# A change to a kernel

A Trainium2 kernel in Tile for eight cores. Each change is traced through the code before it is run; then its result is given, and at the end why.

## The inputs

From the reference program:

~~~python
D_MODEL = 2048
BATCH = 1
SEQ = 512
DEPTH = 1
D_MIX = D_MODEL
CHUNK = 128
SGU_GROUPS = 8
SGU_DIM = (D_MIX // 2) // SGU_GROUPS
SGU_WIDTH = SGU_GROUPS * SGU_DIM
HEAD_DIM = 64
N_Q_HEADS = (D_MIX // 2) // HEAD_DIM
N_KV_HEADS = 2
WINDOW = 128
ATTN_WIDTH = N_Q_HEADS * HEAD_DIM
KV_WIDTH = N_KV_HEADS * HEAD_DIM
IN_WIDTH = 2 * SGU_WIDTH + ATTN_WIDTH + 2 * KV_WIDTH
PEER_HEADS = 8
N_KEYS = 128
N_EXPERTS = N_KEYS * N_KEYS
PEER_TOPK = 16
D_QUERY = 256
EXPERT_BLOCK = 128
EPS = 1e-6
kernel_name = "hybrid_gmlp_swa_sink_peer_block"
_first_inputs = setup_float32
_narrow_inputs = setup_float32
_drawn_inputs = setup_float32
def setup_float32(seed: int = 0) -> dict:
    key = jax.random.key(0)
    ks = jax.random.split(key, 16)
    L = DEPTH
    def nrm(k, shape, scale):
        return jax.random.normal(k, shape, jnp.float32) * scale
    return {
        "x": nrm(ks[0], (BATCH, SEQ, D_MODEL), 1.0),
        "norm1_g": 1.0 + nrm(ks[1], (L, D_MODEL), 0.01),
        "w_in": nrm(ks[2], (L, D_MODEL, IN_WIDTH), D_MODEL ** -0.5),
        "sgu_ln_g": 1.0 + nrm(ks[3], (L, SGU_GROUPS, SGU_DIM), 0.01),
        "sgu_ln_b": nrm(ks[4], (L, SGU_GROUPS, SGU_DIM), 0.01),
        "w_spatial": nrm(ks[5], (L, SGU_GROUPS, CHUNK, CHUNK), CHUNK ** -0.5),
        "b_spatial": 1.0 + nrm(ks[6], (L, SGU_GROUPS, CHUNK), 0.01),
        "attn_sinks": nrm(ks[7], (L, N_Q_HEADS), 0.5),
        "w_out": nrm(ks[8], (L, D_MIX, D_MODEL), D_MIX ** -0.5),
        "norm2_g": 1.0 + nrm(ks[9], (L, D_MODEL), 0.01),
        "w_query": nrm(ks[10], (L, D_MODEL, PEER_HEADS * D_QUERY), D_MODEL ** -0.5),
        "sub_keys": nrm(ks[11], (L, 2, N_KEYS, D_QUERY // 2), (D_QUERY // 2) ** -0.5),
        "expert_down": nrm(ks[12], (L, N_EXPERTS, D_MODEL), D_MODEL ** -0.5),
        "expert_up": nrm(ks[13], (L, N_EXPERTS, D_MODEL), PEER_HEADS ** -0.5),
        "norm_f_g": 1.0 + nrm(ks[14], (D_MODEL,), 0.01),
    }
def setup_float32(seed=0):
    import zlib
    import numpy as np
    out = dict(_first_inputs(seed))
    spreads = {}
    factors = {}
    for name, (base, spread) in spreads.items():
        noise = np.random.default_rng([zlib.crc32(name.encode()), seed]).standard_normal(out[name].shape)
        drawn = base * np.exp(spread * noise) if base else spread * noise
        out[name] = __import__('jax').numpy.asarray(drawn.astype(out[name].dtype))
    for name, factor in factors.items():
        out[name] = (out[name] * factor).astype(out[name].dtype)
    return out
def setup_float32(seed=0):
    out = dict(_narrow_inputs(seed))
    wider = {'norm1_g': 4.32,
     'sgu_ln_g': 7.29,
     'sgu_ln_b': 7.58,
     'b_spatial': 5.83,
     'attn_sinks': 11.51,
     'norm2_g': 3.79,
     'norm_f_g': 6.27}
    for name, times in wider.items():
        mean = out[name].mean()
        out[name] = (mean + times * (out[name] - mean)).astype(out[name].dtype)
    return out
def setup_float32(seed=0):
    import zlib
    import numpy as np
    out = dict(_drawn_inputs(seed))
    spreads = {}
    factors = {}
    for name, (base, spread) in spreads.items():
        noise = np.random.default_rng([zlib.crc32(name.encode()), seed]).standard_normal(out[name].shape)
        drawn = base * np.exp(spread * noise) if base else spread * noise
        out[name] = __import__('jax').numpy.asarray(drawn.astype(out[name].dtype))
    for name, factor in factors.items():
        out[name] = (out[name] * factor).astype(out[name].dtype)
    return out
def setup_inputs():
    return {k: jnp.asarray(v).astype(jnp.bfloat16) for k, v in setup_float32(0).items()}
~~~

## The kernel

This version passes the check below. Parts that the changes do not touch are left out, as marked.

~~~python
from contextlib import ExitStack
import concourse.bass as bass
import concourse.tile as tile
from concourse import mybir
BF = mybir.dt.bfloat16
F32 = mybir.dt.float32
U32 = mybir.dt.uint32
ALU = mybir.AluOpType
ACTF = mybir.ActivationFunctionType
AX = mybir.AxisListType
ALL = ("core_a", "core_b", "hbm")
GROUPS = [list(range(8))]
EPS = 1e-6
NEG = -1e30
MARK = -3e38
ON_PE = (0, 1)
def input_shard_spec():
    return {
        "sgu_ln_g": (None, ALL, None),
        "sgu_ln_b": (None, ALL, None),
        "w_spatial": (None, ALL, None, None),
        "b_spatial": (None, ALL, None),
# ... lines 23 to 29 left out
def kernel(tc, ins, outs):
# ... lines 31 to 40 left out
    with es:
# ... lines 42 to 44 left out
        P = es.enter_context(tc.sbuf_pool(name="persist", bufs=1))
        PS = es.enter_context(tc.psum_pool(name="ps", bufs=1))
        def pg(shape=(128, 512), dt=F32, name="pg"):
            return PS.tile(list(shape), dt, name=name, tag="g", bufs=4)
        def pt(shape=(128, 1024), dt=BF, name="pt"):
            return PS.tile(list(shape), dt, name=name, tag="t", bufs=2)
        def pd(shape=(128, 1024), dt=BF, name="pd"):
            return PS.tile(list(shape), dt, name=name, tag="d", bufs=2)
        ident = P.tile([128, 128], BF, name="ident")
        blk1 = P.tile([128, 128], BF, name="blk1")
        half = P.tile([128, 1], F32, name="half")
        dT = [P.tile([128, 16, 128], BF, name=f"dT{i}") for i in range(16)]
        h2T = P.tile([128, 2, 8, 2, 256], BF, name="h2T")
        x2 = P.tile([128, 4, 256], BF, name="x2")
        gf = P.tile([128, 256], BF, name="gf")
        skT = P.tile([128, 2, 128], BF, name="skT")
        qTr = P.tile([128, 2, 512], BF, name="qTr")
        rbc2 = P.tile([128, 512], BF, name="rbc2")
        xt = P.tile([128, 4, 256], BF, name="xt")
        xr = P.tile([128, 2, 512], BF, name="xr")
        p1 = ExitStack()
        A = p1.enter_context(tc.sbuf_pool(name="p1", bufs=1))
        gsm = A.tile([16, 128], BF, name="gsm")
        wsp = A.tile([128, 128], BF, name="wsp")
        g2s = A.tile([1, 256], BF, name="g2s")
        bsp = A.tile([1, 128], BF, name="bsp")
        snk = A.tile([128, 2], BF, name="snk")
        lng = A.tile([128, 2, 128], BF, name="lng")
        sk = A.tile([128, 2, 128], BF, name="sk")
        wo = A.tile([128, 16, 256], BF, name="wo")
        xo = A.tile([128, 4, 256], BF, name="xo")
        wq = A.tile([128, 16, 256], BF, name="wq")
        dns = []
        dn_pool = []
        def load_dn():
            i = len(dns)
            if 3 <= i < 5:
                dn = dn_pool[0].tile([128, 2048], BF, name=f"dnx{i}")
            else:
                dn = P.tile([128, 2048], BF, name="dn", tag="dn", bufs=3)
            src = down_d[128 * i:128 * (i + 1), :]
            if i in ON_PE:
                nc.sync.dma_start(out=dn[:], in_=src)
            else:
                for e in range(4):
                    nc.sync.dma_start(out=dn[:, 512 * e:512 * (e + 1)],
                                      in_=src[32 * e:32 * (e + 1)].rearrange("a (g c) -> g a c", g=4))
            dns.append(dn)
        def dp_pe(i, hf):
            tp = pd(name="dp")
            v = dns[i][:].rearrange("e (p k) -> e k p", k=16)
            for k in range(8):
                nc.tensor.transpose(tp[:, 128 * k:128 * (k + 1)], v[:, 8 * hf + k], ident[:])
            return i, hf, tp
        def dp_ev(st, eng="a"):
            i, hf, tp = st
            dst = dT[i][:, 8 * hf:8 * hf + 8, :].rearrange("p k e -> p (k e)")
            if eng == "a":
                nc.scalar.copy(dst, tp[:])
            else:
                nc.vector.tensor_copy(dst, tp[:])
        def dpv(i, hf):
            v = dns[i][:].rearrange("p (e b k) -> p k e b", e=4, k=16)
            nc.vector.transpose(dT[i][:, 8 * hf:8 * hf + 8, :].rearrange("p k (e a) -> p k e a", e=4),
                                v[:, 8 * hf:8 * hf + 8])
        onef = A.tile([128, 128], F32, name="onef")
        oneb = A.tile([128, 128], BF, name="oneb")
        identf = A.tile([128, 128], F32, name="identf")
        mask = A.tile([128, 2, 256], BF, name="mask")
        kz = [A.tile([128, 512], BF, name=f"kz{h}") for h in range(2)]
        io_p = A.tile([128, 128], mybir.dt.int32, name="io_p")
        io_f = A.tile([128, 128], F32, name="io_f")
        g1T = A.tile([128, 16], F32, name="g1T")
        ss = A.tile([128, 4], F32, name="ss")
        rstd = A.tile([128, 4], F32, name="rstd")
        dg = A.tile([128, 4, 128], F32, name="dg")
        rbc1 = A.tile([128, 512], F32, name="rbc1")
        g2T = A.tile([128, 2], F32, name="g2T")
        wspT = A.tile([128, 128], BF, name="wspT")
        snf = A.tile([128, 2], F32, name="snf")
        vk = A.tile([128, 4, 192], BF, name="vk")
        vg = A.tile([128, 4, 128], BF, name="vg")
        qT = A.tile([128, 512], BF, name="qT")
        ut = A.tile([128, 512], BF, name="ut")
        uT = A.tile([128, 512], BF, name="uT")
        mx = A.tile([128, 2, 2, 2], F32, name="mx")
        nmx = A.tile([128, 2, 2, 2], F32, name="nmx")
        esk = A.tile([128, 2, 2, 2], F32, name="esk")
        den = A.tile([128, 2, 2, 2], F32, name="den")
        bst = A.tile([128, 4, 6], F32, name="bst")
        mv = A.tile([128, 4, 2], F32, name="mv")
        rs = A.tile([128, 4], F32, name="rs")
        vn = A.tile([128, 4, 128], BF, name="vn")
        aT = A.tile([128, 512], BF, name="aT")
        at = A.tile([128, 512], BF, name="at")
        gT = A.tile([128, 1], F32, name="gT")
        Cb = A.tile([128, 128], F32, name="Cb")
        rstd8 = A.tile([128, 4], F32, name="rstd8")
        p0 = ExitStack()
        A0 = p0.enter_context(tc.sbuf_pool(name="p0", bufs=1))
        xs = [A0.tile([128, 2048], BF, name="xs", tag="xs", bufs=4) for _ in range(4)]
        CH = ((0, 4), (4, 8), (8, 16))
        wi = [A0.tile([128, b - a, 512], BF, name=f"wi{a}") for a, b in CH]
        junk = A0.tile([128, 2048], BF, name="junk")
        xT = A0.tile([128, 16, 512], BF, name="xT")
        w_v = w_in.rearrange("(k p) c -> p k c", p=128)
        nc.scalar.dma_start(out=gsm[:], in_=ins["norm1_g"][0].rearrange("(k p) -> k p", p=128))
        def load_x(T):
            nc.sync.dma_start(out=xs[T][:], in_=x[128 * T:128 * (T + 1), :])
# ... lines 154 to 172 left out
        zero = A.tile([128, 512], BF, name="zero")
# ... lines 174 to 198 left out
        gfl = ins["norm_f_g"].rearrange("(c n) -> c n", c=8).unsqueeze(1).to_broadcast([8, 16, 256])
        def rsqrt(dst, src, scale):
            nc.gpsimd.tensor_scalar(out=dst, in0=src, scalar1=scale, scalar2=EPS, op0=ALU.mult, op1=ALU.add)
            nc.gpsimd.tensor_tensor(out=dst, in0=dst, in1=half[:, 0:1].to_broadcast([128, dst.shape[-1]]), op=ALU.pow)
        def keep_warm(n, warm=None):
            if warm is None:
                warm = pd((128, 512), F32, name="warm")
            for _ in range(n):
                nc.tensor.matmul(warm[:], zero[:, 0:128], zero[:], start=True, stop=True)
# ... lines 208 to 211 left out
        def xpose(T):
            for hf in range(2):
                tp = pt() if hf == 0 else pd()
                for k in range(8):
                    kk = hf * 8 + k
                    nc.tensor.transpose(tp[:, 128 * k:128 * (k + 1)], xs[T][:, 128 * kk:128 * (kk + 1)], ident[:])
                dst = xT[:, hf * 8:hf * 8 + 8, 128 * T:128 * (T + 1)]
                src = tp[:].rearrange("p (k t) -> p k t", k=8)
                if hf == 0:
                    nc.vector.tensor_copy(dst, src)
                else:
                    nc.scalar.copy(dst, src)
        def sumsq(T):
            nc.scalar.activation(out=junk[:], in_=xs[T][:], func=ACTF.Square, accum_out=ss[:, T:T + 1])
        def gain(c, k0=None, k1=None):
            for kk in range(k0 or CH[c][0], k1 or CH[c][1]):
                w = wi[c][:, kk - CH[c][0], :]
                nc.vector.tensor_scalar(out=w, in0=w, scalar1=g1T[:, kk:kk + 1], scalar2=None, op0=ALU.mult)
# ... lines 230 to 233 left out
        def proj(c, p, k0=0, k1=4):
            cs = slice(256 * p, 256 * p + 256)
            for k in range(k0, k1):
                kk = 4 * c + k
                wk_ = wi[min(c, 2)][:, kk - CH[min(c, 2)][0], :]
                wvk = wk_.rearrange("p (m z c) -> p m z c", m=2, z=2)
                for b in range(2):
                    T = 2 * p + b
                    nc.tensor.matmul(zn[p][:, b, :], xT[:, kk, 128 * T:128 * (T + 1)], wvk[:, :, 1, :],
                                     start=(kk == 0 and b == 0), stop=(kk == 15 and b == 1))
                nc.tensor.matmul(qu[p][:, 0, :], wk_[:, 256:384], xT[:, kk, cs], start=(kk == 0), stop=False)
                nc.tensor.matmul(qu[p][:, 1, :], wk_[:, 0:128], xT[:, kk, cs], start=False, stop=(kk == 15))
        xpose(0)
        xpose(1)
        sumsq(0)
        sumsq(1)
        gain(0)
        proj(0, 0)
        xpose(2)
        xpose(3)
        sumsq(2)
        sumsq(3)
        gain(1)
        proj(0, 1)
        proj(1, 0)
        proj(1, 1)
        gain(2, 8, 12)
        rsqrt(rstd[:], ss[:], 1.0 / 2048)
        nc.gpsimd.tensor_scalar(out=rstd8[:], in0=rstd[:], scalar1=0.125, scalar2=0.0, op0=ALU.mult, op1=ALU.add)
        nc.vector.tensor_tensor(out=dg[:], in0=identf[:].unsqueeze(1).to_broadcast([128, 4, 128]),
                                in1=rstd[:].unsqueeze(2).to_broadcast([128, 4, 128]), op=ALU.mult)
        gain(2, 12, 16)
        rbp = pt((128, 512), F32, name="rbp")
        nc.tensor.matmul(rbp[:], onef[:], dg[:].rearrange("p a b -> p (a b)"), start=True, stop=True)
        nc.scalar.copy(rbc1[:], rbp[:])
        proj(2, 0)
        smq = pt(name="smq")
        for d in range(2):
            nc.tensor.transpose(smq[:, 2 * d:2 * d + 1], g2s[:].rearrange("o (p d) -> o d p", d=2)[:, d], ident[0:1, 0:1])
        nc.tensor.transpose(smq[:, 4:5], lng[0:1, 0, :], ident[0:1, 0:1])
        nc.tensor.transpose(smq[:, 128:256], wsp[:], ident[:])
        nc.tensor.transpose(smq[:, 256:384], sk[:, 0, :], ident[:])
        nc.tensor.transpose(smq[:, 384:512], sk[:, 1, :], ident[:])
        nc.vector.tensor_copy(g2T[:], smq[:, 0:4:2])
        nc.vector.tensor_copy(gT[:], smq[:, 4:5])
        nc.vector.tensor_copy(wspT[:], smq[:, 128:256])
        nc.vector.tensor_copy(skT[:].rearrange("p a b -> p (a b)"), smq[:, 256:512])
        nc.vector.tensor_scalar(out=snf[:], in0=snk[:], scalar1=8.0, scalar2=None, op0=ALU.mult)
        proj(3, 0)
        def z_keys(p):
            for T in (2 * p, 2 * p + 1):
                nc.vector.tensor_scalar(out=vk[:, T, 64:192].rearrange("p (r c) -> p r c", r=2),
                                        in0=zn[p][:, T % 2, 128:192].unsqueeze(1).to_broadcast([128, 2, 64]),
                                        scalar1=rstd[:, T:T + 1], scalar2=None, op0=ALU.mult)
        def z_query(p):
            cs = slice(256 * p, 256 * p + 256)
            nc.vector.tensor_copy(qT[:, cs], qu[p][:, 0, :])
        def z_gelu(p):
            cs = slice(256 * p, 256 * p + 256)
            nc.vector.tensor_tensor(out=ut[:, cs], in0=qu[p][:, 1, :], in1=rbc1[:, cs], op=ALU.mult)
            for T in (2 * p, 2 * p + 1):
                nc.scalar.activation(out=vg[:, T, :], in_=zn[p][:, T % 2, 0:128], func=ACTF.Gelu, scale=rstd[:, T:T + 1])
            nc.scalar.activation(out=uT[:, cs], in_=ut[:, cs], func=ACTF.Gelu)
        def z_values(p):
            for T in (2 * p, 2 * p + 1):
                nc.scalar.activation(out=vk[:, T, 0:64], in_=zn[p][:, T % 2, 192:256], func=ACTF.Copy,
                                     scale=rstd[:, T:T + 1])
        def ln_stats(p):
            for T in (2 * p, 2 * p + 1):
                nc.vector.bn_stats(out=bst[:, T, :], in_=vg[:, T, :])
                nc.vector.bn_aggr(out=mv[:, T, :], in_=bst[:, T, :])
            rsqrt(rs[:, 2 * p:2 * p + 2], mv[:, 2 * p:2 * p + 2, 1], 1.0)
        def ln_apply(p):
            for T in (2 * p, 2 * p + 1):
                nc.vector.tensor_scalar(out=vn[:, T, :], in0=vg[:, T, :], scalar1=mv[:, T, 0:1], scalar2=rs[:, T:T + 1],
                                        op0=ALU.subtract, op1=ALU.mult)
        def keys(p):
            cs = slice(256 * p, 256 * p + 256)
            tk = pt((128, 256), name="tk")
            for b in range(2):
                nc.tensor.transpose(tk[:, 128 * b:128 * (b + 1)], vk[:, 2 * p + b, 64:192], ident[:])
            nc.vector.tensor_copy(kz[0][0:64, cs], tk[0:64, :])
            nc.scalar.copy(kz[1][64:128, cs], tk[64:128, :])
        scs = {}
        def scores(p):
            for h in range(2):
                sc = scs[p, h] = pg((128, 2, 256), name="sc")
                mk = mask[:] if p == 0 else mask[:, 1, :].unsqueeze(1).to_broadcast([128, 2, 256])
                nc.tensor.matmul(sc[:], ident[:], mk, start=True, stop=False)
                for b in range(2):
                    T = 2 * p + b
                    lo = 128 if T == 0 else 0
                    nc.tensor.matmul(sc[:, b, lo:256], qT[:, 128 * T:128 * (T + 1)],
                                     kz[h][:, 128 * T - 128 + lo:128 * T + 128], start=False, stop=(b == 1))
        sk8 = snf[:].unsqueeze(2).to_broadcast([128, 2, 2])
        def maxes(p):
            for h in range(2):
                nc.vector.tensor_reduce(out=mx[:, p, h, :], in_=scs[p, h][:], axis=AX.X, op=ALU.max)
            nc.vector.tensor_tensor(out=mx[:, p], in0=mx[:, p], in1=rstd[:, 2 * p:2 * p + 2].unsqueeze(1).to_broadcast([128, 2, 2]),
                                    op=ALU.mult)
            nc.vector.tensor_tensor(out=mx[:, p], in0=mx[:, p], in1=sk8, op=ALU.max)
            nc.vector.tensor_scalar(out=nmx[:, p], in0=mx[:, p], scalar1=-0.125, scalar2=None, op0=ALU.mult)
            nc.vector.tensor_tensor(out=esk[:, p], in0=sk8, in1=mx[:, p], op=ALU.subtract)
        pb = [A.tile([128, 2, 2, 256], BF, name=f"pb{p}") for p in range(2)]
        def exps(p):
            for h in range(2):
                for b in range(2):
                    T = 2 * p + b
                    nc.scalar.activation(out=pb[p][:, h, b, :], in_=scs[p, h][:, b, :], func=ACTF.Exp,
                                         scale=rstd8[:, T:T + 1], bias=nmx[:, p, h, b:b + 1],
                                         accum_out=den[:, p, h, b:b + 1])
            nc.scalar.activation(out=esk[:, p], in_=esk[:, p], func=ACTF.Exp, scale=0.125)
        def gated_mix(p):
            cs = slice(256 * p, 256 * p + 256)
            sp = pt((128, 256), F32, name="sp")
            for b in range(2):
                nc.tensor.matmul(sp[:, 128 * b:128 * (b + 1)], vn[:, 2 * p + b, :], wspT[:], start=(b == 0), stop=(b == 1))
            nc.vector.scalar_tensor_tensor(out=at[:, cs].rearrange("p (b t) -> p b t", b=2),
                                           in0=sp[:].rearrange("p (b t) -> p b t", b=2), scalar=gT[:],
                                           in1=Cb[:].unsqueeze(1).to_broadcast([128, 2, 128]), op0=ALU.mult, op1=ALU.add)
            nc.vector.tensor_tensor(out=aT[:, cs], in0=at[:, cs], in1=uT[:, cs], op=ALU.mult)
        def gated_send(p):
            ia = cc.remote_dma_broadcast_einops(aTf[p][:], aT[:, 256 * p:256 * p + 256], remote_sem=cc.sems[p],
                                                repeat="R p x -> S p R x")
            cc.wait_inc(cc.sems[p], ia, acquire=[aTf[p][:]])
        def att_norm(p):
            nc.vector.tensor_tensor(out=den[:, p], in0=den[:, p], in1=esk[:, p], op=ALU.add)
            nc.vector.reciprocal(den[:, p], den[:, p])
            tpp = pt((128, 2, 2, 2, 128), name="tpp")
            for h in range(2):
                for b in range(2):
                    nc.vector.tensor_scalar(out=pb[p][:, h, b, :], in0=pb[p][:, h, b, :], scalar1=den[:, p, h, b:b + 1],
                                            scalar2=None, op0=ALU.mult)
                    for s in range(2):
                        nc.tensor.transpose(tpp[:, h, b, s, :], pb[p][:, h, b, 128 * s:128 * (s + 1)], ident[:])
            return tpp
        def att_evac(tpp):
            pT = A.tile([128, 2, 2, 2, 128], BF, name="pT", tag="pT", bufs=2)
            nc.vector.tensor_copy(pT[:, 0], tpp[:, 0])
            nc.scalar.copy(pT[:, 1], tpp[:, 1])
            return pT
        def att_out(p, pT):
            ob = pt((128, 256), F32, name="ob")
            for h in range(2):
                for b in range(2):
                    T = 2 * p + b
                    ss_ = [1] if T == 0 else [0, 1]
                    for s in ss_:
                        nc.tensor.matmul(ob[64 * h:64 * h + 64, 128 * b:128 * (b + 1)], vk[:, T - 1 + s, 0:64],
                                         pT[:, h, b, s, :], start=(s == ss_[0]), stop=(s == 1))
            cs = slice(256 * p, 256 * (p + 1))
            nc.vector.tensor_copy(bT[:, cs], ob[:])
            ib = cc.remote_dma_broadcast_einops(bTf[p][:], bT[:, cs], remote_sem=cc.sems[2 + p], repeat="R p x -> S p R x")
            cc.wait_inc(cc.sems[2 + p], ib, acquire=[bTf[p][:]])
        z_keys(0)
        z_query(0)
# ... lines 390 to 410 left out
        A0 = p0.enter_context(tc.sbuf_pool(name="p0b", bufs=1))
        aTf = [A0.tile([128, 8, 256], BF, name=f"aTf{p}") for p in range(2)]
        bTf = [A0.tile([128, 8, 256], BF, name=f"bTf{p}") for p in range(2)]
        sq8 = [A0.tile([8, 256], F32, name=f"sq8{p}") for p in range(2)]
        C1 = ExitStack()
        cc = C1.enter_context(tc.collective(replica_groups=GROUPS, sems=8,
                                            shared_outs=[t[:] for t in aTf + bTf + sq8] + [h2T[:]]))
        dn_pool.append(A0)
        bT = A0.tile([128, 512], BF, name="bT")
        load_dn()
        load_dn()
        gated_send(0)
        keys(1)
# ... lines 424 to 426 left out
        h2l = [A0.tile([128, 2, 256], BF, name=f"h2l{p}") for p in range(2)]
        x2q = [A0.tile([128, 2, 256], BF, name=f"x2q{p}") for p in range(2)]
        ssr = [A0.tile([1, 256], F32, name=f"ssr{p}") for p in range(2)]
        xps = []
        def x_start(p):
            xps.append(pg((128, 2, 256), name="xp"))
            for d in range(2):
                for b in range(2):
                    nc.tensor.matmul(xps[p][:, d, 128 * b:128 * (b + 1)], xo[:, 2 * p + b, d:256:2], ident[:],
                                     start=(d == 0 and b == 0), stop=False)
        def x_part(p, z, ds=(0, 1)):
            for d in ds:
                for k in range(8):
                    nc.tensor.matmul(xps[p][:, d, :], wo[:, 8 * z + k, d:256:2], (aTf, bTf)[z][p][:, k, :],
                                     start=False, stop=(z == 1 and d == 1 and k == 7))
        def x_evac(p):
            cs = slice(256 * p, 256 * (p + 1))
            nc.vector.tensor_scalar(out=h2l[p][:, 0, :], in0=xps[p][:, 0, :], scalar1=g2T[:, 0:1], scalar2=None, op0=ALU.mult)
            nc.scalar.activation(out=h2l[p][:, 1, :], in_=xps[p][:, 1, :], func=ACTF.Copy, scale=g2T[:, 1:2])
            ih = cc.remote_dma_broadcast_einops(h2T[:, p].rearrange("p c d x -> p (c d x)"),
                                                h2l[p][:].rearrange("p d x -> p (d x)"),
                                                remote_sem=cc.sems[4 + p], repeat="R (i c) x -> S (R i) (c x)",
                                                sizes=dict(i=16, c=8))
            cc.wait_inc(cc.sems[4 + p], ih, acquire=[h2T[:, p]])
            nc.scalar.activation(out=x2q[p][:], in_=xps[p][:], func=ACTF.Square)
            nc.scalar.copy(xr[:, :, cs], xps[p][:])
        def x_sq(p):
            ssp = pt((1, 256), F32, name="ssp")
            for d in range(2):
                nc.tensor.matmul(ssp[:], oneb[:, 0:1], x2q[p][:, d, :], start=(d == 0), stop=(d == 1))
            nc.vector.tensor_copy(ssr[p][:], ssp[:])
            isq = cc.remote_dma_broadcast_einops(sq8[p][:], ssr[p][:], remote_sem=cc.sems[6 + p], repeat="R p x -> S (R p) x")
            cc.wait_inc(cc.sems[6 + p], isq, acquire=[sq8[p][:]])
        def x_trans(T):
            xtp = pt((128, 256), name="xtp")
            for d in range(2):
                nc.tensor.transpose(xtp[:, 128 * d:128 * (d + 1)], xr[:, d, 128 * T:128 * (T + 1)], ident[:])
            nc.scalar.copy(xt[:, T, :].rearrange("p (m d) -> p d m", d=2), xtp[:].rearrange("p (d m) -> p d m", d=2))
        qps = []
        def q_part(p, k0, k1):
            if k0 == 0:
                qps.append(pg((128, 2, 256), name="qp"))
            for kk in range(k0, k1):
                for s in range(2):
                    nc.tensor.matmul(qps[p][:, s, :], wq[:, kk, 128 * s:128 * (s + 1)], h2T[:, p, kk // 2, kk % 2, :],
                                     start=(kk == 0 and s == 0), stop=(kk == 15 and s == 1))
        r2c = [A0.tile([128, 2], F32, name=f"r2c{p}") for p in range(2)]
        dg2 = [A0.tile([128, 2, 128], F32, name=f"dg2{p}") for p in range(2)]
        def r2_col(p):
            r2p = pt((128, 2), F32, name="r2p")
            for b in range(2):
                nc.tensor.matmul(r2p[:, b:b + 1], sq8[p][:, 128 * b:128 * (b + 1)], onef[0:8, 0:1], start=True, stop=True)
            nc.vector.tensor_copy(r2c[p][:], r2p[:])
            rsqrt(r2c[p][:], r2c[p][:], 1.0 / 2048)
        def r2_row(p):
            nc.vector.tensor_tensor(out=dg2[p][:], in0=identf[:].unsqueeze(1).to_broadcast([128, 2, 128]),
                                    in1=r2c[p][:].unsqueeze(2).to_broadcast([128, 2, 128]), op=ALU.mult)
            rb2 = pt((128, 256), F32, name="rb2")
            nc.tensor.matmul(rb2[:], onef[:], dg2[p][:].rearrange("p a b -> p (a b)"), start=True, stop=True)
            nc.scalar.copy(rbc2[:, 256 * p:256 * p + 256], rb2[:])
        def q_evac(p):
            cs = slice(256 * p, 256 * p + 256)
            nc.vector.tensor_tensor(out=qTr[:, :, cs], in0=qps[p][:], in1=rbc2[:, cs].unsqueeze(1).to_broadcast([128, 2, 256]),
                                    op=ALU.mult)
        def h2_scale(p, c0=0, c1=8):
            for c in range(c0, c1):
                nc.vector.tensor_tensor(out=h2T[:, p, c], in0=h2T[:, p, c], op=ALU.mult,
                                        in1=rbc2[:, 256 * p:256 * p + 256].unsqueeze(1).to_broadcast([128, 2, 256]))
        tpp0 = att_norm(0)
        keep_warm(2)
        maxes(1)
        exps(1)
        x_start(0)
        x_start(1)
        pT0 = att_evac(tpp0)
        x_part(0, 0)
        att_out(0, pT0)
        ln_stats(1)
        tpp1 = att_norm(1)
        ln_apply(1)
        gated_mix(1)
        pT1 = att_evac(tpp1)
        att_out(1, pT1)
        gated_send(1)
        d0 = [dp_pe(0, 0), dp_pe(0, 1)]
        load_dn()
        dp_ev(d0[0])
        dp_ev(d0[1])
        dpv(2, 0)
        dpv(2, 1)
        dpv(3, 0)
        x_part(0, 1)
        x_evac(0)
        x_part(1, 0, (0,))
        x_sq(0)
        x_part(1, 0, (1,))
        dpv(3, 1)
        dpv(4, 0)
        x_part(1, 1)
        x_evac(1)
        keep_warm(2)
        x_sq(1)
        dpv(4, 1)
        dpv(5, 0)
        q_part(0, 0, 2)
        x_trans(0)
        q_part(0, 2, 4)
        x_trans(1)
        q_part(0, 4, 6)
        r2_col(0)
        dpv(5, 1)
        d1 = [dp_pe(1, 0), dp_pe(1, 1)]
        dp_ev(d1[0])
        load_dn()
        load_dn()
        q_part(0, 6, 14)
        r2_row(0)
        dp_ev(d1[1])
        q_part(0, 14, 16)
        q_evac(0)
        nc.vector.tensor_scalar(out=io_p[:], in0=io_p[:], scalar1=15, scalar2=None, op0=ALU.bitwise_and)
        nc.vector.tensor_copy(io_f[:], io_p[:])
        nc.vector.tensor_scalar(out=blk1[:], in0=io_f[:], scalar1=0.0, scalar2=None, op0=ALU.is_equal)
        h2_scale(0, 0, 3)
        q_part(1, 0, 2)
        x_trans(2)
        q_part(1, 2, 4)
        x_trans(3)
        r2_col(1)
        h2_scale(0, 3, 8)
        q_part(1, 4, 14)
        r2_row(1)
        q_part(1, 14, 16)
        q_evac(1)
        def down_tile(i, dp, mid=None):
            for kk in range(16):
                if kk == 8 and mid is not None:
                    mid()
                nc.tensor.matmul(dp[:], dT[i][:, kk, :], h2T[:, :, kk // 2, kk % 2, :], start=(kk == 0), stop=(kk == 15))
        dp0 = pg(name="dpm")
        down_tile(0, dp0)
        h2_scale(1)
        for _ in range(2):
            load_dn()
        C1.close()
        order.close()
        es.enter_context(tc.manual_schedule(engines={mybir.EngineType.PE, mybir.EngineType.DVE, mybir.EngineType.SP}))
        nc.gpsimd.dma_start(out=gf[:], in_=gfl)
        p0.close()
        p1.close()
        B = es.enter_context(tc.sbuf_pool(name="p2", bufs=1))
        gat = B.tile([128, 4, 16, 128], BF, name="gat")
        nc.vector.tensor_tensor(out=dp0[:, 256:512], in0=dp0[:, 256:512], in1=rbc2[:, 256:512], op=ALU.mult)
        nc.scalar.activation(out=gat[:, :, 0, :], in_=dp0[:].rearrange("p (q t) -> p q t", q=4), func=ACTF.Gelu)
        io_j = B.tile([128, 128], F32, name="io_j")
        iota = B.tile([128, 128, 8], BF, name="iota")
        nc.gpsimd.iota(io_j[:], pattern=[[1, 128]], base=0, channel_multiplier=0, allow_small_or_imprecise_dtypes=True)
        nc.gpsimd.tensor_copy(iota[:], io_j[:].unsqueeze(2).to_broadcast([128, 128, 8]))
        io16_ = B.tile([128, 16], BF, name="io16")
        nc.gpsimd.tensor_copy(io16_[:], io_j[:, 0:16])
        io16 = io16_[:]
        rcv = [B.tile([16, 8, 48], BF, name=f"rcv{q}") for q in range(4)]
        Gr = [B.tile([128, 8, 16, 16], BF, name=f"Gr{q}") for q in range(4)]
# ... lines 590 to 593 left out
        def route_c(q):
            rc3 = rc3s[q] = B.tile([16, 3, 8, 16], BF, name="rc3", tag="rc3", bufs=2)
            nc.vector.tensor_copy(rc3[:], rcv[q][:].rearrange("t r (c k) -> t c r k", c=3))
        def route_p(*qs):
            for q in qs:
                ptr = pt((128, 3, 16), name="ptr")
                for c in range(3):
                    nc.tensor.transpose(ptr[:, c, :], rc3s[q][:, c].rearrange("t r k -> t (r k)"), ident[0:16, 0:16])
                IJW = IJWs[q] = B.tile([128, 3, 16], BF, name="IJW", tag="IJW", bufs=4)
                nc.scalar.copy(IJW[:], ptr[:])
        def route_o(q, tb):
            IJW = IJWs[q]
            oA = B.tile([128, 128, 8], BF, name="oA", tag="oA", bufs=2)
            oB = B.tile([128, 128, 8], BF, name="oB", tag="oB", bufs=2)
            ohs[q, tb] = oA, oB
            def bc(c):
                return IJW[:, c, 8 * tb:8 * tb + 8].unsqueeze(1).to_broadcast([128, 128, 8])
            nc.vector.tensor_tensor(out=oA[:], in0=iota[:], in1=bc(0), op=ALU.is_equal)
            nc.vector.tensor_tensor(out=oB[:], in0=iota[:], in1=bc(1), op=ALU.is_equal)
            nc.vector.tensor_tensor(out=oA[:], in0=oA[:], in1=bc(2), op=ALU.mult)
        def route_g(q, tb):
            if tb == 0:
                Gss[q] = B.tile([128, 8, 16, 16], BF, name="Gs", tag="Gs", bufs=2)
            Gs = Gss[q]
            oA, oB = ohs[q, tb]
            for t4 in range(2):
                gp = pt((128, 512), F32, name="gp")
                for u in range(4):
                    nc.tensor.matmul(gp[:, 128 * u:128 * (u + 1)], oB[:, :, 4 * t4 + u], oA[:, :, 4 * t4 + u],
                                     start=True, stop=True)
                t0 = 8 * tb + 4 * t4
                nc.scalar.copy(Gs[:, :, :, t0:t0 + 4].rearrange("p s i t -> p t (s i)"),
                               gp[:].rearrange("p (t e) -> p t e", t=4))
            if tb == 0:
                return
            ig = cc.remote_dma_broadcast_einops(Gr[q][:].rearrange("p r i t -> p r (i t)"),
                                                Gs[:].rearrange("p s i t -> p s (i t)"),
                                                remote_sem=cc.sems[4 + q], rearrange="R p S x -> S p R x")
            cc.wait_inc(cc.sems[4 + q], ig, acquire=[Gr[q][:]])
        ix2 = cc.remote_dma_broadcast_einops(x2[:].rearrange("p q n -> p (q n)"), xt[:].rearrange("p q n -> p (q n)"),
                                             remote_sem=cc.sems[8], rearrange="R (S i) x -> S (R i) x", sizes=dict(i=16))
        cc.wait_inc(cc.sems[8], ix2, acquire=[x2[:]])
        ssb = B.tile([128, 4, 256], F32, name="ssb")
        for q in range(4):
            rsp = pt((128, 256), F32, name="rsp")
            for s in range(2):
                nc.tensor.matmul(rsp[:, 128 * s:128 * (s + 1)], qTr[:, s, 128 * q:128 * (q + 1)], skT[:, s, :],
                                 start=True, stop=True)
            nc.scalar.copy(ssb[:, q, :], rsp[:])
        def topk(q):
            v = B.tile([128, 2, 16], F32, name="v", tag="v", bufs=2)
            ix = B.tile([128, 2, 16], U32, name="ix", tag="ix", bufs=2)
            ixf = B.tile([128, 2, 16], BF, name="ixf", tag="ixf", bufs=2)
            for s in range(2):
                sv = ssb[:, q, 128 * s:128 * (s + 1)]
                wk = B.tile([128, 128], F32, name="wk", tag="wk", bufs=2)
                nc.vector.max(out=v[:, s, 0:8], in_=sv)
# ... lines 651 to 661 left out
            cd = B.tile([128, 16, 16], F32, name="cd", tag="cd", bufs=2)
            cw = B.tile([128, 256], F32, name="cw", tag="cw", bufs=2)
# ... lines 664 to 666 left out
            tv = B.tile([128, 16], F32, name="tv", tag="tv", bufs=2)
            ti = B.tile([128, 16], U32, name="ti", tag="ti", bufs=2)
# ... lines 669 to 678 left out
            nm = B.tile([128, 1], F32, name="nm", tag="nm", bufs=2)
            zs = B.tile([128, 1], F32, name="zs", tag="zs", bufs=2)
# ... lines 681 to 683 left out
            ab = B.tile([128, 2, 16], U32, name="ab", tag="ab", bufs=2)
            abf = B.tile([128, 2, 16], BF, name="abf", tag="abf", bufs=2)
# ... lines 686 to 691 left out
            pk = B.tile([128, 3, 16], BF, name="pk", tag="pk", bufs=2)
            ef = B.tile([128, 2, 16], F32, name="ef", tag="ef", bufs=2)
            ohs_ = []
            for s in range(2):
                oh = B.tile([128, 16, 16], BF, name="oh", tag="oh", bufs=4)
# ... lines 697 to 715 left out
        def zipped(*gens):
            gens = list(gens)
            while gens:
                gens = [g for g in gens if next(g, 1) is None]
        def expand(i):
            while len(dns) < min(16, i + 3):
                load_dn()
            dpv(i, 0)
            dpv(i, 1)
            load_up()
        up = [B.tile([128, 2048], BF, name=f"up{i}") for i in range(8)]
        up = [u[:] for u in up] + [dT[i][:].rearrange("p k e -> p (k e)") for i in range(8)]
        nup = [0]
        def load_up():
            i = nup[0]
            if i == 16:
                return
            nup[0] += 1
            nc.sync.dma_start(out=up[i], in_=up_d[128 * i:128 * (i + 1), :])
        def gate(q, i0, i1):
            gv = gat[:, q, i0:i1].rearrange("p i (r t) -> p i r t", r=8)
            nc.vector.tensor_tensor(out=gv, in0=gv, in1=Gr[q][:, :, i0:i1].rearrange("p r i t -> p i r t"), op=ALU.mult)
        ev = [(topk, 0, 1, {24: (6, 7)}), (expand, 8),
              (topk, 2, 3, {4: (9,), 9: (10,), 14: (11,), 20: (12,), 25: (13,)})]
        for e in ev:
            if e[0] is expand:
                expand(e[1])
                continue
            gens, n = [topk(e[1]), topk(e[2])], 0
            while gens:
                gens = [g for g in gens if next(g, 1) is None]
                n += 1
                for t in e[3].get(n, ()):
                    expand(t)
            if e[1] == 0:
                route_c(0)
                route_c(1)
        for i in range(1, 16):
            dp = pg(name="dpm")
            if i == 13:
                route_o(0, 0)
                expand(14)
                route_o(0, 1)
                expand(15)
                route_c(2)
                route_c(3)
                route_g(0, 0)
            if i == 14:
                route_g(0, 1)
            down_tile(i, dp, (lambda: route_p(0, 1)) if i == 11 else (lambda: route_p(2, 3)) if i == 15 else None)
            nc.scalar.activation(out=gat[:, :, i, :], in_=dp[:].rearrange("p (q t) -> p q t", q=4), func=ACTF.Gelu)
            if i >= 7:
                load_up()
# ... lines 769 to 773 left out
        y2 = B.tile([128, 4, 256], BF, name="y2")
        epst = B.tile([128, 1], F32, name="epst")
        nc.gpsimd.memset(epst[:], EPS)
        def gemm_up(q, banks, ns, i0, i1):
            for i in range(i0, i1):
                for n in ns:
                    nc.tensor.matmul(banks[n][:], gat[:, q, i, :], up[i][:, 512 * n:512 * (n + 1)],
                                     start=(i == 0), stop=(i == 15))
        def reduce_out(q, banks, ns):
            ys = dT[8 + q][:].rearrange("p k e -> p (k e)")
            for n in ns:
                if n % 2 == 0:
# ... lines 786 to 796 left out
        def finish_tile(q, sb):
            fg = dT[12 + q][:].rearrange("p k e -> p (k e)")
            x3 = B.tile([128, 256], F32, name="x3", tag="x3", bufs=1)
            s3 = B.tile([128, 1], F32, name="s3", tag="s3", bufs=2)
            s3b = B.tile([128, 1], BF, name="s3b", tag="s3b", bufs=2)
            jk3 = B.tile([128, 256], BF, name="jk3", tag="jk3", bufs=1)
            fo = B.tile([128, 256], BF, name="fo", tag="fo", bufs=2)
# ... lines 804 to 816 left out
        def banks_for(q):
            return [pg(name="yb") if q % 2 == 0 else (pt if n % 2 == 0 else pd)((128, 512), F32, name="yb2")
                    for n in range(4)]
# ... lines 820 to 847 left out
~~~

## The check

Each version is built for the chip and then run in the instruction-level simulator with its race detector on. The run must end, and the outputs must be finite and agree with the reference within bounds. A version can fail by a data race, a semaphore race, a deadlock, NaN or inf, wrong values, a read of memory that it has not written, or a refusal by the build. The simulator fills memory that was never written with NaN and refuses most reads of bytes that still belong to an earlier tile. Tile gives a tile its slot at its first write; tiles of one tag take their slots in the order in which the code first writes them, while other ready work may be reordered; a deadlock over slots is found when the kernel is built.

## Change 1, to the kernel above

~~~diff
--- before.py
+++ after.py
@@ -117,7 +117,7 @@
         g1T = A.tile([128, 16], F32, name="g1T")
         ss = A.tile([128, 4], F32, name="ss")
         rstd = A.tile([128, 4], F32, name="rstd")
-        dg = A.tile([128, 4, 128], F32, name="dg")
+        dg = A.tile([128, 4, 128], BF, name="dg")
         rbc1 = A.tile([128, 512], F32, name="rbc1")
         g2T = A.tile([128, 2], F32, name="g2T")
         wspT = A.tile([128, 128], BF, name="wspT")
@@ -257,14 +257,13 @@
         proj(0, 1)
         proj(1, 0)
         proj(1, 1)
-        gain(2, 8, 12)
         rsqrt(rstd[:], ss[:], 1.0 / 2048)
         nc.gpsimd.tensor_scalar(out=rstd8[:], in0=rstd[:], scalar1=0.125, scalar2=0.0, op0=ALU.mult, op1=ALU.add)
-        nc.vector.tensor_tensor(out=dg[:], in0=identf[:].unsqueeze(1).to_broadcast([128, 4, 128]),
-                                in1=rstd[:].unsqueeze(2).to_broadcast([128, 4, 128]), op=ALU.mult)
-        gain(2, 12, 16)
+        for T in range(4):
+            nc.vector.tensor_scalar(out=dg[:, T, :], in0=ident[:], scalar1=rstd[:, T:T + 1], scalar2=None, op0=ALU.mult)
+        gain(2)
         rbp = pt((128, 512), F32, name="rbp")
-        nc.tensor.matmul(rbp[:], onef[:], dg[:].rearrange("p a b -> p (a b)"), start=True, stop=True)
+        nc.tensor.matmul(rbp[:], oneb[:], dg[:].rearrange("p a b -> p (a b)"), start=True, stop=True)
         nc.scalar.copy(rbc1[:], rbp[:])
         proj(2, 0)
         smq = pt(name="smq")
@@ -367,10 +366,13 @@
                     for s in range(2):
                         nc.tensor.transpose(tpp[:, h, b, s, :], pb[p][:, h, b, 128 * s:128 * (s + 1)], ident[:])
             return tpp
-        def att_evac(tpp):
+        def att_evac(tpp, both=True):
             pT = A.tile([128, 2, 2, 2, 128], BF, name="pT", tag="pT", bufs=2)
-            nc.vector.tensor_copy(pT[:, 0], tpp[:, 0])
-            nc.scalar.copy(pT[:, 1], tpp[:, 1])
+            if both:
+                nc.vector.tensor_copy(pT[:, 0], tpp[:, 0])
+                nc.scalar.copy(pT[:, 1], tpp[:, 1])
+            else:
+                nc.vector.tensor_copy(pT[:], tpp[:])
             return pT
         def att_out(p, pT):
             ob = pt((128, 256), F32, name="ob")
@@ -429,27 +431,28 @@
         ssr = [A0.tile([1, 256], F32, name=f"ssr{p}") for p in range(2)]
         xps = []
         def x_start(p):
-            xps.append(pg((128, 2, 256), name="xp"))
+            xps.append([pg((128, 256), name="xp") for _ in range(2)])
             for d in range(2):
                 for b in range(2):
-                    nc.tensor.matmul(xps[p][:, d, 128 * b:128 * (b + 1)], xo[:, 2 * p + b, d:256:2], ident[:],
-                                     start=(d == 0 and b == 0), stop=False)
-        def x_part(p, z, ds=(0, 1)):
-            for d in ds:
-                for k in range(8):
-                    nc.tensor.matmul(xps[p][:, d, :], wo[:, 8 * z + k, d:256:2], (aTf, bTf)[z][p][:, k, :],
-                                     start=False, stop=(z == 1 and d == 1 and k == 7))
+                    nc.tensor.matmul(xps[p][d][:, 128 * b:128 * (b + 1)], xo[:, 2 * p + b, d:256:2], ident[:],
+                                     start=(b == 0), stop=False)
+        def x_part(p, z, d):
+            for k in range(8):
+                nc.tensor.matmul(xps[p][d][:], wo[:, 8 * z + k, d:256:2], (aTf, bTf)[z][p][:, k, :],
+                                 start=False, stop=(z == 1 and k == 7))
         def x_evac(p):
             cs = slice(256 * p, 256 * (p + 1))
-            nc.vector.tensor_scalar(out=h2l[p][:, 0, :], in0=xps[p][:, 0, :], scalar1=g2T[:, 0:1], scalar2=None, op0=ALU.mult)
-            nc.scalar.activation(out=h2l[p][:, 1, :], in_=xps[p][:, 1, :], func=ACTF.Copy, scale=g2T[:, 1:2])
+            nc.vector.tensor_scalar(out=h2l[p][:, 0, :], in0=xps[p][0][:], scalar1=g2T[:, 0:1], scalar2=None, op0=ALU.mult)
+            nc.scalar.activation(out=h2l[p][:, 1, :], in_=xps[p][1][:], func=ACTF.Copy, scale=g2T[:, 1:2])
             ih = cc.remote_dma_broadcast_einops(h2T[:, p].rearrange("p c d x -> p (c d x)"),
                                                 h2l[p][:].rearrange("p d x -> p (d x)"),
                                                 remote_sem=cc.sems[4 + p], repeat="R (i c) x -> S (R i) (c x)",
                                                 sizes=dict(i=16, c=8))
             cc.wait_inc(cc.sems[4 + p], ih, acquire=[h2T[:, p]])
-            nc.scalar.activation(out=x2q[p][:], in_=xps[p][:], func=ACTF.Square)
-            nc.scalar.copy(xr[:, :, cs], xps[p][:])
+            for d in range(2):
+                nc.scalar.activation(out=x2q[p][:, d, :], in_=xps[p][d][:], func=ACTF.Square)
+            for d in range(2):
+                nc.scalar.copy(xr[:, d, cs], xps[p][d][:])
         def x_sq(p):
             ssp = pt((1, 256), F32, name="ssp")
             for d in range(2):
@@ -470,20 +473,15 @@
                 for s in range(2):
                     nc.tensor.matmul(qps[p][:, s, :], wq[:, kk, 128 * s:128 * (s + 1)], h2T[:, p, kk // 2, kk % 2, :],
                                      start=(kk == 0 and s == 0), stop=(kk == 15 and s == 1))
-        r2c = [A0.tile([128, 2], F32, name=f"r2c{p}") for p in range(2)]
-        dg2 = [A0.tile([128, 2, 128], F32, name=f"dg2{p}") for p in range(2)]
-        def r2_col(p):
-            r2p = pt((128, 2), F32, name="r2p")
-            for b in range(2):
-                nc.tensor.matmul(r2p[:, b:b + 1], sq8[p][:, 128 * b:128 * (b + 1)], onef[0:8, 0:1], start=True, stop=True)
-            nc.vector.tensor_copy(r2c[p][:], r2p[:])
-            rsqrt(r2c[p][:], r2c[p][:], 1.0 / 2048)
+        r2s = [A0.tile([128, 256], F32, name=f"r2s{p}") for p in range(2)]
+        epsa = A0.tile([128, 1], F32, name="epsa")
+        nc.gpsimd.memset(epsa[:], EPS)
         def r2_row(p):
-            nc.vector.tensor_tensor(out=dg2[p][:], in0=identf[:].unsqueeze(1).to_broadcast([128, 2, 128]),
-                                    in1=r2c[p][:].unsqueeze(2).to_broadcast([128, 2, 128]), op=ALU.mult)
             rb2 = pt((128, 256), F32, name="rb2")
-            nc.tensor.matmul(rb2[:], onef[:], dg2[p][:].rearrange("p a b -> p (a b)"), start=True, stop=True)
-            nc.scalar.copy(rbc2[:, 256 * p:256 * p + 256], rb2[:])
+            nc.tensor.matmul(rb2[:], onef[0:8, :], sq8[p][:], start=True, stop=True)
+            nc.scalar.activation(out=r2s[p][:], in_=rb2[:], func=ACTF.Sqrt, scale=1.0 / 2048, bias=epsa[:])
+            nc.vector.reciprocal(r2s[p][:], r2s[p][:])
+            nc.vector.tensor_copy(rbc2[:, 256 * p:256 * p + 256], r2s[p][:])
         def q_evac(p):
             cs = slice(256 * p, 256 * p + 256)
             nc.vector.tensor_tensor(out=qTr[:, :, cs], in0=qps[p][:], in1=rbc2[:, cs].unsqueeze(1).to_broadcast([128, 2, 256]),
@@ -497,87 +495,72 @@
         maxes(1)
         exps(1)
         x_start(0)
-        x_start(1)
-        pT0 = att_evac(tpp0)
-        x_part(0, 0)
+        pT0 = att_evac(tpp0, False)
+        x_part(0, 0, 0)
         att_out(0, pT0)
+        x_part(0, 0, 1)
         ln_stats(1)
         tpp1 = att_norm(1)
+        x_start(1)
         ln_apply(1)
-        gated_mix(1)
         pT1 = att_evac(tpp1)
         att_out(1, pT1)
+        gated_mix(1)
         gated_send(1)
         d0 = [dp_pe(0, 0), dp_pe(0, 1)]
         load_dn()
         dp_ev(d0[0])
         dp_ev(d0[1])
         dpv(2, 0)
+        x_part(0, 1, 0)
+        x_part(0, 1, 1)
+        x_evac(0)
+        x_part(1, 0, 0)
+        x_sq(0)
+        x_part(1, 0, 1)
         dpv(2, 1)
         dpv(3, 0)
-        x_part(0, 1)
-        x_evac(0)
-        x_part(1, 0, (0,))
-        x_sq(0)
-        x_part(1, 0, (1,))
+        x_part(1, 1, 0)
+        x_part(1, 1, 1)
+        x_evac(1)
+        x_trans(0)
+        x_trans(1)
+        x_sq(1)
+        d1 = [dp_pe(1, 0), dp_pe(1, 1)]
+        load_dn()
+        load_dn()
         dpv(3, 1)
         dpv(4, 0)
-        x_part(1, 1)
-        x_evac(1)
-        keep_warm(2)
-        x_sq(1)
         dpv(4, 1)
-        dpv(5, 0)
-        q_part(0, 0, 2)
-        x_trans(0)
-        q_part(0, 2, 4)
-        x_trans(1)
-        q_part(0, 4, 6)
-        r2_col(0)
-        dpv(5, 1)
-        d1 = [dp_pe(1, 0), dp_pe(1, 1)]
+        q_part(0, 0, 4)
+        r2_row(0)
         dp_ev(d1[0])
-        load_dn()
-        load_dn()
-        q_part(0, 6, 14)
-        r2_row(0)
         dp_ev(d1[1])
-        q_part(0, 14, 16)
+        q_part(0, 4, 16)
         q_evac(0)
-        nc.vector.tensor_scalar(out=io_p[:], in0=io_p[:], scalar1=15, scalar2=None, op0=ALU.bitwise_and)
-        nc.vector.tensor_copy(io_f[:], io_p[:])
-        nc.vector.tensor_scalar(out=blk1[:], in0=io_f[:], scalar1=0.0, scalar2=None, op0=ALU.is_equal)
         h2_scale(0, 0, 3)
         q_part(1, 0, 2)
         x_trans(2)
         q_part(1, 2, 4)
         x_trans(3)
-        r2_col(1)
+        q_part(1, 4, 6)
+        r2_row(1)
         h2_scale(0, 3, 8)
-        q_part(1, 4, 14)
-        r2_row(1)
-        q_part(1, 14, 16)
+        q_part(1, 6, 16)
         q_evac(1)
-        def down_tile(i, dp, mid=None):
-            for kk in range(16):
-                if kk == 8 and mid is not None:
-                    mid()
-                nc.tensor.matmul(dp[:], dT[i][:, kk, :], h2T[:, :, kk // 2, kk % 2, :], start=(kk == 0), stop=(kk == 15))
-        dp0 = pg(name="dpm")
-        down_tile(0, dp0)
-        h2_scale(1)
         for _ in range(2):
             load_dn()
         C1.close()
         order.close()
         es.enter_context(tc.manual_schedule(engines={mybir.EngineType.PE, mybir.EngineType.DVE, mybir.EngineType.SP}))
+        nc.vector.tensor_scalar(out=io_p[:], in0=io_p[:], scalar1=15, scalar2=None, op0=ALU.bitwise_and)
+        nc.vector.tensor_copy(io_f[:], io_p[:])
+        nc.vector.tensor_scalar(out=blk1[:], in0=io_f[:], scalar1=0.0, scalar2=None, op0=ALU.is_equal)
         nc.gpsimd.dma_start(out=gf[:], in_=gfl)
         p0.close()
         p1.close()
         B = es.enter_context(tc.sbuf_pool(name="p2", bufs=1))
         gat = B.tile([128, 4, 16, 128], BF, name="gat")
-        nc.vector.tensor_tensor(out=dp0[:, 256:512], in0=dp0[:, 256:512], in1=rbc2[:, 256:512], op=ALU.mult)
-        nc.scalar.activation(out=gat[:, :, 0, :], in_=dp0[:].rearrange("p (q t) -> p q t", q=4), func=ACTF.Gelu)
         io_j = B.tile([128, 128], F32, name="io_j")
         iota = B.tile([128, 128, 8], BF, name="iota")
         nc.gpsimd.iota(io_j[:], pattern=[[1, 128]], base=0, channel_multiplier=0, allow_small_or_imprecise_dtypes=True)
@@ -634,12 +617,23 @@
                                              remote_sem=cc.sems[8], rearrange="R (S i) x -> S (R i) x", sizes=dict(i=16))
         cc.wait_inc(cc.sems[8], ix2, acquire=[x2[:]])
         ssb = B.tile([128, 4, 256], F32, name="ssb")
-        for q in range(4):
-            rsp = pt((128, 256), F32, name="rsp")
-            for s in range(2):
-                nc.tensor.matmul(rsp[:, 128 * s:128 * (s + 1)], qTr[:, s, 128 * q:128 * (q + 1)], skT[:, s, :],
-                                 start=True, stop=True)
-            nc.scalar.copy(ssb[:, q, :], rsp[:])
+        def route_s(*qs):
+            for q in qs:
+                rsp = pt((128, 256), F32, name="rsp")
+                for s in range(2):
+                    nc.tensor.matmul(rsp[:, 128 * s:128 * (s + 1)], qTr[:, s, 128 * q:128 * (q + 1)], skT[:, s, :],
+                                     start=True, stop=True)
+                nc.scalar.copy(ssb[:, q, :], rsp[:])
+        def down_tile(i, dp, mid={}):
+            for kk in range(16):
+                if kk in mid:
+                    mid[kk]()
+                nc.tensor.matmul(dp[:], dT[i][:, kk, :], h2T[:, :, kk // 2, kk % 2, :], start=(kk == 0), stop=(kk == 15))
+        dp0 = pg(name="dpm")
+        down_tile(0, dp0, {4: lambda: route_s(0, 1), 12: lambda: route_s(2, 3)})
+        h2_scale(1)
+        nc.vector.tensor_tensor(out=dp0[:, 256:512], in0=dp0[:, 256:512], in1=rbc2[:, 256:512], op=ALU.mult)
+        nc.scalar.activation(out=gat[:, :, 0, :], in_=dp0[:].rearrange("p (q t) -> p q t", q=4), func=ACTF.Gelu)
         def topk(q):
             v = B.tile([128, 2, 16], F32, name="v", tag="v", bufs=2)
             ix = B.tile([128, 2, 16], U32, name="ix", tag="ix", bufs=2)
@@ -735,7 +729,7 @@
         def gate(q, i0, i1):
             gv = gat[:, q, i0:i1].rearrange("p i (r t) -> p i r t", r=8)
             nc.vector.tensor_tensor(out=gv, in0=gv, in1=Gr[q][:, :, i0:i1].rearrange("p r i t -> p i r t"), op=ALU.mult)
-        ev = [(topk, 0, 1, {24: (6, 7)}), (expand, 8),
+        ev = [(topk, 0, 1, {10: (5,), 24: (6, 7)}), (expand, 8),
               (topk, 2, 3, {4: (9,), 9: (10,), 14: (11,), 20: (12,), 25: (13,)})]
         for e in ev:
             if e[0] is expand:
@@ -762,7 +756,7 @@
                 route_g(0, 0)
             if i == 14:
                 route_g(0, 1)
-            down_tile(i, dp, (lambda: route_p(0, 1)) if i == 11 else (lambda: route_p(2, 3)) if i == 15 else None)
+            down_tile(i, dp, {11: {8: lambda: route_p(0, 1)}, 15: {8: lambda: route_p(2, 3)}}.get(i, {}))
             nc.scalar.activation(out=gat[:, :, i, :], in_=dp[:].rearrange("p (q t) -> p q t", q=4), func=ACTF.Gelu)
             if i >= 7:
                 load_up()
~~~

### Trace

1. The hunks, in order.
 - `dg` goes from F32 to BF, in pool `p1`.
 - `gain(2, 8, 12)` and `gain(2, 12, 16)` become `gain(2)`. `dg` is built by four `tensor_scalar` from `ident`. The `rbp` matmul takes `oneb`.
 - `att_evac(tpp, both=True)` can copy all of `tpp` on the vector engine.
 - `xps[p]` becomes two PSUM tiles of tag `g`. `x_part` takes one `d`, and `x_evac` reads per `d`.
 - `r2_col`, `r2c`, `dg2` go. `r2s`, `epsa` and a Sqrt-based `r2_row` come, on tag `t`.
 - The main sequence is reordered. `dpv(5, *)`, one `keep_warm(2)` and the early `down_tile(0)`/`h2_scale(1)` leave it. The `io_p` lines move behind `order.close()`.
 - `route_s` replaces the score loop and runs inside `down_tile(0)`; `mid` becomes a dict.
 - `ev` gains `10: (5,)`, and the `down_tile` call in the loop passes a dict.

2. `dg`. For T = 0..3, `dg[:, T, :]` is `ident` times `rstd[:, T:T+1]`, so all 512 columns are written. Both matmul operands are now bf16, and the output `rbp` is [128, 512] F32, exactly 2 KiB, one bank. Each output column sums one nonzero product, so the only loss is rounding `rstd` to bf16, below half a percent, in `rbc1`. `rbc1` only scales `ut`, which is itself bf16. Is `oneb` wholly written? Its fill is in a left-out part; a visible later use takes `oneb[:, 0:1]` on 128 partitions. It is declared [128, 128] beside `onef`, so an unfilled remainder cannot be shown from the printed lines; it stays a small residue.

3. `gain(2)`: `k0 or CH[c][0]` gives 8 and `k1 or CH[c][1]` gives 16, so kk = 8..15, each once, before `proj(2, 0)` first reads `wi[2]`. Closed.

4. `att_evac(tpp0, False)`: `pT` and `tpp` are [128, 2, 2, 2, 128] bf16. That is four free dims, within the 4-D operand layout the Trainium skill gives in its SBUF page, and both are contiguous, 1024 elements. The write goes to SBUF, so the PSUM rule of 4-byte writes is not touched. One PSUM input only. Closed.

5. Tag `g`, bufs=4. First writes in the visible part: the sc tiles, `xp` 0a, 0b, 1a, 1b, qp0, qp1, dp0, dpm. Does `x_start(0)` wait on something issued later? It needs two released slots; `scs[0, *]` belong to p = 0, while `scs[1, *]` are last read by `exps(1)`, issued just before. `x_start(1)` needs the other two, and `exps(1)` is again earlier. qp0 and qp1 take the slots of xp 0a, 0b, last read by `nc.scalar.copy(xr[:, d, cs], xps[p][d][:])` in `x_evac(0)`, issued before `q_part(0, 0, 4)`. dp0 needs an xp 1 slot, last read in `x_evac(1)`. No tile waits for a reader placed after it on the tensor queue.

6. Accumulation in `xp`. For each d, b = 0 has `start=True` and clears the bits of that bank; b = 1 writes columns 128:256 with the bits clear, which overwrites. Then 16 matmuls (z = 0 and 1, k = 0..7) add over all 256 columns. The calls are (0,0,0), (0,0,1), (0,1,0), (0,1,1), (1,0,0), (1,0,1), (1,1,0), (1,1,1): every pair once. The last carries `stop`. Two tiles pad to separate banks, so neither start clears the other's sums. The vector read of d = 0 and the scalar read of d = 1 are now in different banks, so the simultaneous reads do not collide; the later scalar reads of d = 0 share a tensor with the vector read, and Tile orders those.

7. Receives. `x_part(0, 0, 0)` reads `aTf[0]` after `gated_send(0)`; `x_part(0, 1, 0)` comes after `att_out(0, pT0)`; `x_part(1, 0, 0)` after `gated_send(1)`; `x_part(1, 1, 0)` after `att_out(1, pT1)`. The send order per core stays a0, b0, b1, a1, and all cores run the same code. Semaphore numbers (p, 2+p, 4+p, 6+p) are as before, one per transfer, so no other increment can meet a wait.

8. Tag `t`, bufs=2: tpp0, ob0, tpp1, ob1, sp1, ssp0, xtp0, xtp1, ssp1, rb2(0), xtp2, xtp3, rb2(1), rsp x4. Does any tile have a reader after the second next first write? tpp0 is read by `att_evac(tpp0, False)` before ob0. tpp1 is read before ob1, and sp1 comes after that. All others are read in the call that writes them. Tag `d`: d1's two tiles need d0's, evacuated by `dp_ev(d0[*])` earlier. No cycle.

9. `x_trans(0)` and `x_trans(1)` read `xr[:, :, 0:256]`, written by `x_evac(0)`; T = 2, 3 come after `x_evac(1)`. All four precede the `ix2` transfer of `xt`.

10. `r2_row`: lhsT `onef[0:8, :]` is [8, 128], rhs `sq8[p][:]` is [8, 256], so the output [128, 256] holds the sum of the eight cores' squares on every partition. Then Sqrt of x/2048 + EPS with `epsa` [128, 1] filled by memset before, then `reciprocal`: the same function as the power -0.5. `sq8[p]` is acquired in `x_sq(p)`, called earlier for both p. `rbc2` is written before `q_evac(p)`. Space: `r2s` takes the 2 KiB that `dg2` gave up; `epsa` is tiny.

11. Scaling. `q_part(0, 4, 16)` ends before `h2_scale(0, 0, 3)`, and c = 3..7 follow. The new `down_tile(0, dp0, ...)` reads half 0 scaled and half 1 unscaled; `h2_scale(1)` follows it, and `dp0[:, 256:512]` is multiplied by `rbc2[:, 256:512]`. Tiles 1..15 read both halves scaled. `h2T`, `rbc2`, `qTr`, `skT` and `dT` are in `persist`, so `p0.close()` and `p1.close()` leave them.

12. `route_s` at kk = 4 and kk = 12 writes tag `t` banks while dp0's group is open in a tag `g` bank. `start=True` clears only its own bank. q = 0..3 are all copied into `ssb` before `topk` is called. Inside topk some lines are left out; its input is the same.

13. Moved `io_p` lines still precede `p1.close()`, and `blk1` is in `persist`. Its consumers are not printed before this point.

14. `dns`. `dpv(5, 0)` before the second pair of loads in the passing code requires dn0..dn5 by then; the printed lines give three loads there, so at least three are in left-out lines. With three: 5 after d0, 6 and 7 after d1, 8 and 9 last. Slots after that hold 5, 6, 7. Load 8 now waits for `dpv(5, *)` in `expand(5)`, at n = 10. Can the SP queue then block something `dpv(5)` needs? dn5 is loaded ahead of load 8. Load 9 already waited for `dpv(6)` at n = 24 in the passing order, a later point than n = 10. `expand(5)` needs len ≥ 8 and finds 10. Vector work up to `dpv(5, *)` does not wait on load 8. No cycle.

15. The extra `load_up()`. `expand` of 5..13 is nine calls, so `up[8]`, which is `dT[0]`, is loaded in `expand(13)`, before the loop. Is `dT[0]` still needed? Its only down read is `down_tile(0, dp0, ...)`, now before the `ev` loop, and the write waits for that read under Tile. At i = 7, `up[9]` overwrites `dT[1]`, read at i = 1; at i = 12, `up[14]` overwrites `dT[6]`; at i = 13, `expand(14)` loads `up[15]` into `dT[7]`, read at i = 7. `if i == 16` stops the rest. All sixteen load, none early. `dT[5]` is written at n = 10, before `down_tile(5)`.

16. The dict `mid`: i = 11 and 15 get key 8; others get `{}`. Same points as before.

17. Nothing found fails. The riskiest new access is the ninth `load_up` into `dT[0]`, closed by `down_tile(0, dp0, {4: ...})` standing before `ev`; next is load 8 waiting on `expand(5)`, closed by load 9's later wait on `expand(6)`. The residue is the unseen fill of `oneb` and small rounding of `rbc1`. The forecast is a pass.

Verdict before the run: it passes the check (chance of passing: 86 in 100).

### Result

The version passed the check.

## Why change 1 passed

A near version read memory that it had not written, or went out of bounds:

~~~text
concourse.bass_interp.WorkerFailure: Worker process crashed during simulation: 1 (exit code 1), 2 (exit code 1), 3 (exit code 1), 4 (exit code 1), 5 (exit code 1), 6 (exit code 1), 7 (exit code 1), 8 (exit code 1)
Worker 1 raised RuntimeError: Attempt to read data for sbuf tensor dT5_112 (id: 14) accessed memory that's uninitialized
(The other workers' errors are in this exception's `raised`, and on stderr.)
~~~

From that version to this one:

~~~diff
--- before.py
+++ after.py
@@ -730,5 +730,5 @@
             gv = gat[:, q, i0:i1].rearrange("p i (r t) -> p i r t", r=8)
             nc.vector.tensor_tensor(out=gv, in0=gv, in1=Gr[q][:, :, i0:i1].rearrange("p r i t -> p i r t"), op=ALU.mult)
-        ev = [(topk, 0, 1, {24: (6, 7)}), (expand, 8),
+        ev = [(topk, 0, 1, {10: (5,), 24: (6, 7)}), (expand, 8),
               (topk, 2, 3, {4: (9,), 9: (10,), 14: (11,), 20: (12,), 25: (13,)})]
         for e in ev:
~~~

The weak place is `dT[5]`. The passing kernel before the change filled it early with `dpv(5, 0)`, just before the first `q_part(0, ...)` call, and `dpv(5, 1)`, between two of them. The change deletes both from the main sequence, so another writer must come before `down_tile(5, dp)` in `for i in range(1, 16)`, whose matmuls read `dT[i][:, kk, :]`.

That writer is `expand(5)`, which runs `dpv(i, 0)` and `dpv(i, 1)`. It is called only because `ev` now holds `{10: (5,), 24: (6, 7)}`. The inner loop calls `expand(t)` for each t in `e[3].get(n, ())`, so tile 5 is transposed in round 10 of the first `topk` pair, before the `range(1, 16)` loop is reached.

The near version has `{24: (6, 7)}` in that place. There `expand` covers 6 to 15, `dpv` covers 2 to 4 and `dp_pe` covers 0 and 1, so no instruction writes tile 5 before `down_tile(5, dp)`; `load_up` reuses it as `up[13]` only later, at i = 12. Its message names exactly that tensor: `dT5_112` "accessed memory that's uninitialized". The rule comes from the check: a read of memory that the version has not written fails. The reading instruction is not named; likely it is the first matmul of `down_tile(5, dp)`.

On a chip. No chip run of this version is shown, and a pass in the simulator leaves that open.

The trace in hindsight. The forecast was right. Step 15 decided it, in one closing sentence: "`dT[5]` is written at n = 10, before `down_tile(5)`". Steps 1 and 14 supplied the removed `dpv(5, *)` and the new `10: (5,)`. Step 17, however, ranked "the ninth `load_up` into `dT[0]`" as riskiest; the near version failed at `dT[5]`, which that ranking leaves out.

Recounting step 15: `expand` of 5 to 13 gives nine `load_up` calls, five more follow for i = 7 to 11, so `up[14]` at i = 12 is right.

Step 14's three unseen loads and step 2's fill of `oneb` rest on left-out lines. The pass settles in the simulator the doubt about `oneb`, the rounding of `rbc1` and the load order.

To carry over. When a change deletes one index's producer from a straight sequence and moves it into a table of calls, list every index the later loop reads and name the surviving writer of each, before its first read.
